# A change to a kernel

A Trainium2 kernel in raw Bass. Each change is traced through the code before it is run; then its result is given, and at the end why.

## The inputs

From the reference program:

~~~python
D_MODEL = 1024
BATCH = 1
SEQ = 512
DEPTH = 2
DEC_BATCH = 8
DEC_SEQ = 1
PAST_LEN = 1024
PAGE_SIZE = 128
N_EVEN = (DEPTH + 1) // 2
N_ODD = DEPTH // 2
POOL_WIDTH = D_MODEL // 2
POOL_GROUPS = 4
POOL_GROUP_DIM = POOL_WIDTH // POOL_GROUPS
POOL_WINDOWS = (2, 4, 8, 16)
POOL_STATE = max(POOL_WINDOWS) - 1
RET_HEADS = 4
RET_QK_DIM = 64
RET_V_DIM = (D_MODEL - POOL_WIDTH) // RET_HEADS
RET_CHUNK = 128
ROPE_BASE = 10000.0
RET_QK = RET_HEADS * RET_QK_DIM
RET_V = RET_HEADS * RET_V_DIM
AB_IN = POOL_WIDTH + 2 * RET_QK + 2 * RET_V
FOX_HEADS = 16
FOX_HEAD_DIM = D_MODEL // FOX_HEADS
FOX_BLOCK = 128
FOX_IN = 3 * D_MODEL + FOX_HEADS
N_MEM = 256
MEM_HEADS = 4
MEM_HEAD_DIM = D_MODEL // MEM_HEADS
N_GROUPS = 4
EXPERTS_PER_GROUP = 4
N_EXPERTS = N_GROUPS * EXPERTS_PER_GROUP
EXPERT_HIDDEN = D_MODEL // 4
TOP_K_FINE = 2
DEEPNORM_ALPHA = (2 * DEPTH) ** 0.25
DEEPNORM_BETA = (8 * DEPTH) ** -0.25
LN_EPS = 1e-5
kernel_name = 'hybrid_pool_retention_fox_hmoe_step'
~~~

## The kernel

This version passes the check below. Parts that the changes do not touch are left out, as marked.

~~~python
from contextlib import ExitStack
import numpy as np
import concourse.bass as bass
from concourse import mybir
P = 128
D = 1024
KT = D // P
SEQ = 512
NS = 8
T = SEQ + NS
HALF = T // 2
NCH = SEQ // P
# ... lines 13 to 27 left out
PHASES = [("ab_in", 16, "wide"), ("kv0", 16, "mem"), ("ab_o", 8, "halved"), ("mq0", 8, "halved"), ("mo0", 8, "halved"),
          ("kv1", 16, "late"), ("fox_in", 24, "seven"), ("fox_o", 8, "halved"), ("mq1", 8, "halved"), ("mo1", 8, "halved")]
def groups_of(kind, tiles):
    if kind == "late":
        return [(m, 0) for m in range(EARLY, tiles)]
# ... lines 33 to 39 stand in the diff
def evac_engine(name, m, h):
    if name in ("kv0", "kv1") or name == "ab_in" and m >= 12:
# ... lines 42 to 48 stand in the diff
    return name == "kv0" or name == "ab_in" and pos >= 24
BESIDE = [("ab_in", pos) for pos in range(24, 32)] + [("kv0", pos) for pos in range(16)]
class Projections:
    def __init__(self):
        self.start, self.block0, self.seq = {}, {}, []
        nb = 0
        for name, tiles, kind in PHASES:
            self.start[name], self.block0[name] = len(self.seq), nb
            self.seq += [(name, m, h) for m, h in groups_of(kind, tiles)]
            nb += tiles // 2
        self.blocks = nb
        self.bank, self.prev, last = [], [], {}
# ... lines 61 to 67 stand in the diff
            last[b] = g
        first = self.block0["kv1"]
        self.slot = [None if first <= n < first + EARLY // 2 else n % RING for n in range(nb)]
        self.count = []
        n = {"A": 0, "V": 0}
        for name, m, h in self.seq:
            e = evac_engine(name, m, h)
            n[e] += 1
            self.count.append((e, n[e]))
    def groups(self, name):
        s = self.start[name]
        return [(g, m, h) for g, (nm, m, h) in enumerate(self.seq) if nm == name]
# ... lines 80 to 98 left out
        self.start, self.count = {}, []
# ... lines 100 to 108 left out
ROUTER = {"router_acc": ("parts0", "parts1", "logits", "ranks", "rows"),
          "router_out": ("coarse", "fine", "masks", "gate", "onehots0", "onehots1", "rows", "scales", "overflow"),
          "router_act": ("parts0", "parts1", "coarse", "fine", "gates")}
def ln_parts(q, part=1):
    return q + 1 + q // 4 + (part if q % 4 == 3 else 0) if q >= 0 else 0
PROJ = Projections()
# ... lines 115 to 117 left out
    def put(name, a):
        a = np.asarray(a, np.float32)
        full = np.zeros((P, a.shape[1]), np.float32)
        full[:a.shape[0]] = a
        at[name] = (sum(x.shape[1] for x in c), a.shape[1])
        c.append(full)
# ... lines 124 to 136 left out
    pos = np.concatenate([np.arange(SEQ), np.full(NS, 1024)]).astype(f)
# ... lines 138 to 181 left out
def build(nc, a, o):
# ... lines 183 to 190 left out
    with ctx:
# ... lines 192 to 194 left out
        def S(name):
            if name not in sems:
                sems[name] = ctx.enter_context(nc.semaphore(name))
            return sems[name]
        W = sb("W", [P, 8, 2048])
        X = sb("X", [P, KT, T])
        BIG = sb("BIG", [P, 2 * KT * T])
        O = sb("O", [P, KT, T])
        TMP = sb("TMP", [P, KT, T])
        TOK = sb("TOK", [P, NT * D])
        MKV = sb("MKV", [P, 4 * D])
        CS = sb("CS", [P, CONST.shape[1]])
        PRM = sb("PRM", [P, 104])
        EX = sb("EX", [P, 1040])
# ... lines 209 to 217 left out
        def bank(i, n=1):
            return PS[:, i * 512:(i + n) * 512]
# ... lines 220 to 222 left out
        def view(t, start, *dims):
            n = int(np.prod(dims))
            flat = t[:, start:start + n]
            if len(dims) == 1:
                return flat
            names = "abcd"[:len(dims)]
            return flat.rearrange(f"p ({' '.join(names)}) -> p {' '.join(names)}", **dict(zip(names[1:], dims[1:])))
        def bc(ap, axis, n):
            return ap.unsqueeze(axis).to_broadcast(list(ap.shape[:axis]) + [n] + list(ap.shape[axis:]))
        TMPF = TMP[:, :, :].rearrange("p a b -> p (a b)")
        OF = O[:, :, :].rearrange("p a b -> p (a b)")
        HT_ = view(BIG, 0, 16, T)
# ... lines 235 to 237 left out
        U = view(TMPF, 0, 4, 536)
        ROPE_T = view(TMPF, 2144, 2, HALF)
        QDEC = view(TMPF, 2664, 2, SEQ)
        W1 = view(MKV, 0, 4, 536)
        W2 = view(MKV, 2144, 3, 536)
# ... lines 243 to 305 left out
        def page(quad, j):
            slot = (4, 6, 0)[quad] + j // 2
# ... lines 308 to 310 left out
        Wl = [W[:, s, :].rearrange("p (k n) -> p k n", k=KT) for s in range(6)]
# ... lines 312 to 315 left out
        def routed(l, name, step):
            steps = ROUTER[name]
            return S(name), len(steps) * l + steps.index(step) + 1
        def wait_evac(eng, count):
            e, n = count
            eng.wait_ge(S("proj_A" if e == "A" else "proj_V"), n)
        def wait_out(eng, name, half=None, tiles=range(24)):
            av, vv = PROJ.out(name, half, tiles)
            if av:
                eng.wait_ge(S("proj_A"), av)
            if vv:
                eng.wait_ge(S("proj_V"), vv)
        def wait_tr(eng, name, i=None):
            n = dict((x[0], x[1]) for x in TRANSPOSES)[name]
            last = {}
            for j in range(n if i is None else i + 1):
                e, c = TR.out(name, j)
# ... lines 333 to 347 stand in the diff
        KV_IN = view(BIG, 4096, KT, NMEM)
        KV_W = [view(BIG, at, KT, BW) for at in (0, 2048, 6144)]
        KV_BANK = (3, 0, 1, 3, 0, 1)
        KV_OUT = [view(MKV, NMEM * g, NMEM) for g in range(4)] + [EX[:, NMEM * g:NMEM * (g + 1)] for g in range(2)]
# ... lines 352 to 357 left out
        def arrived(n):
            s_ = PROJ.slot[n]
            c = sum(1 for k in range(n + 1) if PROJ.slot[k] == s_)
            return S(f"w_in{s_}"), 16 * c
# ... lines 362 to 383 left out
        def _(sp):
            def load(n):
                name = [p[0] for p in PHASES if PROJ.block0[p[0]] <= n][-1]
                prev = PROJ.before(n)
                if prev is not None:
                    if n >= FIRST1 and prev < FIRST1:
                        sp.wait_ge(*gu_done(0, FIXED - 2))
                    else:
                        sp.wait_ge(S("proj_acc"), PROJ.released(prev))
                s_, _ = arrived(n)
                sp.dma_start(W[:, PROJ.slot[n], :], w_src[name][n - PROJ.block0[name]]).then_inc(s_, 16)
# ... lines 395 to 404 left out
            def value_quad(i):
                if i >= 3:
                    sp.wait_ge(S("pv"), i - 2)
                elif i == 2:
                    sp.wait_ge(S("proj_acc"), max(PROJ.released(n) for n in range(FOX_IN, FOX_IN + 12) if PROJ.slot[n] < 2))
# ... lines 410 to 415 left out
            def memory_values(l, s_):
                for j in range(4):
                    dst = sample(j).rearrange("p (c n) -> p c n", c=2)
                    sp.dma_start(dst, a["cache_mem_v"][l, 4 * s_ + j].rearrange("(c p) n -> p c n", p=P)).then_inc(S("samples"), 16)
            def fixed_gu(l, r):
                for part in range(4):
                    if r == 0:
                        sp.wait_ge(S("proj_acc"), PROJ.released(PROJ.block0[f"mo{l}"] + part))
                    sp.dma_start(GU_FIXED[r % 2][part], a["moe_w_gu"][l, part // 2, 2 * r + part % 2]).then_inc(S(f"fixed_gu{r % 2}"), 16)
            def fixed_dn(l, r):
                for part in range(2):
                    sp.dma_start(DN_FIXED[part], a["moe_w_down"][l, 2 * r + part]).then_inc(S("fixed_dn"), 16)
            for l in range(2):
                if l == 0:
                    half = KT // 2 * BW
                    sp.dma_start(X[:, 0:4, 0:HALF], a["x"][:, 0, 0:4]).then_inc(S("ld_first"), 16)
                    sp.dma_start(W[:, 0, 0:half], w_src["ab_in"][0][:, 0:half]).then_inc(S("ld_first"), 16)
                    sp.dma_start(X[:, 4:8, 0:HALF], a["x"][:, 0, 4:8]).then_inc(S("ld_x0"), 16)
                    sp.dma_start(W[:, 0, half:2 * half], w_src["ab_in"][0][:, half:2 * half]).then_inc(S("w_in0"), 16)
                    sp.dma_start(X[:, :, HALF:T], a["x"][:, 1]).then_inc(S("ld_x1"), 16)
# ... lines 436 to 507 left out
            for dst, src in ((LNG, a["ln_g"]), (LNB, a["ln_b"])):
                sp.dma_start(dst, src[1, 2:3, :].to_broadcast([P, D])).then_inc(S("ld_ln"), 16)
# ... lines 510 to 515 left out
        def _(pe):
            def mm(out, lhsT, rhs, start=True, stop=True, **kw):
                return nc.tensor.matmul(out, lhsT, rhs, start=start, stop=stop, **kw)
            def group(name, pos, src, n=HALF):
                g, m, h = PROJ.groups(name)[pos]
                if g:
                    pe.wait_ge(*arrived(PROJ.block0[name] + m // 2))
                else:
                    pe.wait_ge(S("ld_first"), 32)
                if PROJ.prev[g] is not None:
                    wait_evac(pe, PROJ.count[PROJ.prev[g]])
                w = Wl[PROJ.slot[PROJ.block0[name] + m // 2]]
                b = bank(PROJ.bank[g])
                for k in range(KT):
                    if g == 0 and k == KT // 2:
                        pe.wait_ge(S("ld_x0"), 16)
# ... lines 532 to 537 left out
                last.then_inc(S("proj_acc"), 1)
            def proj(name, src, ready, hooks={}, n=HALF, until=None):
                for pos, (g, m, h) in list(enumerate(PROJ.groups(name)))[:until]:
                    ready(m, h, pos)
# ... lines 542 to 550 stand in the diff
                        last = mm(out, lhs[:, k, :], rhs[:, k, :], start and k == 0, k == 3, skip_group_check=True)
                    return last
# ... lines 553 to 577 stand in the diff
            done = [0]
            def beside(n):
                for name, pos in BESIDE[done[0]:done[0] + n]:
                    if name == "ab_in":
# ... lines 582 to 632 left out
            def windows():
# ... lines 634 to 638 left out
            def rotate(r):
                wait_out(pe, "ab_in", r % 2, [4 + r // 2])
                if r >= 2:
                    pe.wait_ge(S("rope_used"), r - 1)
                mm(bank(6 + r % 2)[:, 0:HALF], cst("rot"), HT_[:, r // 2, (r % 2) * HALF:(r % 2 + 1) * HALF]).then_inc(S("rope_acc"), 1)
            def mix_pool(g):
                pe.wait_ge(S("pool_diff"), 1)
                for u in (2 * g, 2 * g + 1):
                    if u >= 2:
                        pe.wait_ge(S("pool_out"), u - 1)
                    mm(bank(4 + u % 2)[:, 0:HALF], POOLW[:, u // 2, :], DIFF[:, u // 2, (u % 2) * HALF:(u % 2 + 1) * HALF]).then_inc(S("pool_acc"), 1)
            def key_rows(c):
                if c == 0:
                    pe.wait_ge(S("pool_out"), 8)
                    pe.wait_ge(S("rope_out"), 8)
                transposes("ab_k", c, [(f * P, HT_[:, 2 + f, c * P:(c + 1) * P]) for f in range(2)])
            def value_rows(c):
                transposes("ab_v", c, [(f * P, HT_[:, 4 + f, c * P:(c + 1) * P]) for f in range(4)])
            def both(*steps):
# ... lines 658 to 668 stand in the diff
            value_rows(1)
            beside(1)
# ... lines 671 to 673 left out
            transposes("ab_s", 0, [(f * P, HT_[:, 2 + f, SEQ:T]) for f in range(2)])
            transposes("ab_s", 1, [(f * P, HT_[:, 4 + f, SEQ:T]) for f in range(4)])
# ... lines 676 to 738 left out
            for l in range(2):
                if l == 1:
                    proj("kv1", MEMT[1], lambda m, h, pos: pe.wait_ge(S("ld_mem"), 48 + 8 * EARLY) if pos == 0 else None,
# ... lines 742 to 768 left out
                    def new_logits():
                        wait_out(pe, "fox_in", None, range(16))
                        pe.wait_ge(S("qk_out"), 1)
                        for s_ in range(2):
                            for f in range(KT):
                                for j in range(4):
                                    b = 4 * s_ + j
                                    mm(bank(4)[32 * j:32 * j + 16, s_:s_ + 1], QBLK[:, b, f * 16:(f + 1) * 16], HT_[:, 8 + f, SEQ + b:SEQ + b + 1],
                                       f == 0, f == KT - 1)
                        for j in range(4):
                            last = mm(bank(4)[32 * j:32 * j + 16, 2:4], ident16[:, 0:16], FZ[:, SEQ + j:T:4])
# ... lines 780 to 787 stand in the diff
                    to_rows("fv", TMP, range(NCH))
                    for g in range(2):
                        transposes("fvs", g, [(f * P, TMP[:, 4 * g + f, SEQ:T]) for f in range(4)])
# ... lines 791 to 845 left out
                    hooks = {2: lambda: (flip_pages(0), flip_pages(1)), 4: lambda: (flip_pages(2), flip_pages(3)),
# ... lines 847 to 926 left out
                hooks = {1: lambda: sample_keys(0), 9: lambda: sample_keys(1), 13: flip_sample}
# ... lines 928 to 950 left out
                def early_keys(n):
                    if l == 1:
                        return
                    for u in range(halves[0], halves[0] + n):
                        g, part = divmod(u, 2)
# ... lines 956 to 1053 left out
        def _(dve):
            V = nc.vector
            steps = [0]
            def link(ins):
                steps[0] += 1
                ins.then_inc(S("dve_step"), 1)
                dve.wait_ge(S("dve_step"), steps[0])
            def evac(name, put, hooks={}, until=None):
                for pos, (g, m, h) in list(enumerate(PROJ.groups(name)))[:until]:
                    if evac_engine(name, m, h) == "V":
                        dve.wait_ge(S("proj_acc"), g + 1)
# ... lines 1065 to 1070 stand in the diff
            def ln_cent(q, h, name):
                x = X[:, :, h * HALF:(h + 1) * HALF]
                wait_out(dve, name, h)
# ... lines 1074 to 1077 left out
                V.tensor_tensor(x, x, bc(bank(6)[:, 0:HALF], 1, KT), ALU.subtract).then_inc(S("ln_cent"), 1)
# ... lines 1079 to 1085 left out
            def ln_last_cent(q):
                dve.wait_ge(S("ln_mean"), q + 1)
                for a in range(2):
                    x = X[:, 4 * a:4 * a + 4, HALF:T]
                    V.tensor_tensor(x, x, bc(bank(6)[:, 0:HALF], 1, 4), ALU.subtract).then_inc(S("ln_cent"), 1)
# ... lines 1091 to 1109 left out
            def ln_sum_squares(q, h):
                dve.wait_ge(S("ln_sq"), ln_parts(q))
                V.tensor_reduce(XSUM, TMP[:, :, h * HALF:(h + 1) * HALF].rearrange("p k n -> p n k"), AX.X, ALU.add).then_inc(S("ln_sum"), 1)
# ... lines 1113 to 1132 left out
            def spread_queries():
                wait_out(dve, "fox_in", None, range(8))
# ... lines 1135 to 1143 left out
            def forget_log():
                dve.wait_ge(S("f_ln"), 2)
                V.scalar_tensor_tensor(FZ, FZ, 0.0, FA, ALU.min, ALU.subtract).then_inc(S("logf"), 1)
# ... lines 1147 to 1159 left out
            def past_logits(n):
                s_, g = divmod(n, 2)
                dve.wait_ge(S("qk"), 4 * (n + 1))
                V.scalar_tensor_tensor(LGX[:, s_, g * 512:(g + 1) * 512], bank(4 + n), 0.125, CUM[:, s_, g * 512:(g + 1) * 512],
                                       ALU.mult, ALU.subtract).then_inc(S("qk_out"), 1)
# ... lines 1165 to 1168 left out
            def past_max():
# ... lines 1170 to 1175 left out
                V.tensor_tensor(DN, LNEW, MX, ALU.subtract).then_inc(S("s_max"), 1)
# ... lines 1177 to 1194 left out
            def spread_queries_m(l):
                wait_out(dve, f"mq{l}")
                V.tensor_copy(QM[:, :, 0:32:9], HT_[:, 0:8:2, SEQ:T].rearrange("p f b -> p b f"))
                V.tensor_copy(QM[:, :, 4:32:9], HT_[:, 1:8:2, SEQ:T].rearrange("p f b -> p b f")).then_inc(S("qm"), 1)
# ... lines 1199 to 1211 left out
                put_sample(bank(6), s_)
            V.memset(bank(0, 8), 0.0).then_inc(S("ps_zero"), 1)
# ... lines 1214 to 1222 stand in the diff
                dve.wait_ge(S("ld_const"), 16)
                V.tensor_copy(IDENT_B, ident)
# ... lines 1225 to 1247 stand in the diff
                dve.wait_ge(S("rope_acc"), r + 1)
                wait_out(dve, "ab_in", r % 2, [4 + r // 2])
                V.tensor_tensor(ROPE_T[:, r % 2, :], bank(6 + r % 2)[:, 0:HALF], cst("sin")[:, hc], ALU.mult).then_inc(S("rope_used"), 1)
                link(V.tensor_tensor(x, x, cst("cos")[:, hc], ALU.mult))
                dve.wait_ge(S("rope_used"), r + 1)
                V.tensor_tensor(x, x, ROPE_T[:, r % 2, :], ALU.add).then_inc(S("rope_out"), 1)
            def key_rows(c):
# ... lines 1255 to 1260 stand in the diff
                    V.tensor_tensor(QDEC[:, q, :].rearrange("p (c i) -> p c i", c=NCH), HT_[:, q, 0:SEQ].rearrange("p (c i) -> p c i", c=NCH),
                                           bc(cst("qdec")[:, q * P:(q + 1) * P], 1, NCH), ALU.mult)
                for odd in range(2):
# ... lines 1264 to 1272 stand in the diff
                dve.wait_ge(S("ret_sc"), c + 1)
                for odd in range(2):
# ... lines 1275 to 1295 left out
            for u in range(9):
                if u < 8:
                    x = RO[:, u // 2, (u % 2) * HALF:(u % 2 + 1) * HALF]
                    dve.wait_ge(S("hn_mean"), u + 1)
                    V.tensor_tensor(x, x, bank(4 + u % 2)[:, 0:HALF], ALU.subtract).then_inc(S("hn_cent"), 1)
                if u >= 1:
# ... lines 1302 to 1307 left out
                    V.scalar_tensor_tensor(x, x, PRM[:, 100 + v // 2:101 + v // 2], HT_[:, 8 + v // 2, (v % 2) * HALF:(v % 2 + 1) * HALF],
                                           ALU.mult, ALU.mult).then_inc(S("hn_out"), 1)
            evac("ab_o", residual, ln_hooks(0, "ab_o", 0, 8, 10, 12))
# ... lines 1311 to 1376 stand in the diff
                    for v in range(34):
                        if v < 32:
# ... lines 1379 to 1446 left out
                V.tensor_tensor(CE, C4, bc(CM, 2, 4), ALU.subtract).then_inc(S("router_out"), 1)
# ... lines 1448 to 1454 left out
                V.tensor_tensor(F2, F2, F1, ALU.subtract).then_inc(S("router_out"), 1)
# ... lines 1456 to 1504 left out
                for c in range(2):
                    part = slice(c * NT, (c + 1) * NT)
# ... lines 1507 to 1579 left out
                def row(n, k):
                    t = ORDER[n]
                    w = P if t < NCH else NS
                    return SM[0:w, 720 + 4 * t + k:721 + 4 * t + k]
                def add_second(n):
# ... lines 1585 to 1589 left out
                    V.tensor_scalar(row(n, 1), row(n, 0), -1.0 / D, None, ALU.mult).then_inc(S("z_mv"), 1)
# ... lines 1591 to 1593 left out
                def scale_rows(n):
# ... lines 1595 to 1600 left out
                    V.scalar_tensor_tensor(z, z, row(n, 2), LNB[0:w, :], ALU.mult, ALU.add).then_inc(S("z_rows"), 1)
# ... lines 1602 to 1609 left out
        def _(act):
            A = nc.scalar
            def copy(out, in_, scale=None):
                if scale is None:
                    return A.activation(out, in_, ACT.Copy)
                return A.activation(out, in_, ACT.Copy, scale=scale)
            def put_out(name, pos, put):
                g, m, h = PROJ.groups(name)[pos]
                if evac_engine(name, m, h) == "A":
                    act.wait_ge(S("proj_acc"), g + 1)
                    put(m, h, bank(PROJ.bank[g])).then_inc(S("proj_A"), 1)
            def evac(name, put, hooks={}, until=None):
                for pos in range(len(PROJ.groups(name)))[:until]:
                    put_out(name, pos, put)
                    if pos in hooks:
                        hooks[pos]()
# ... lines 1626 to 1636 left out
            def ln_square(q, h):
                act.wait_ge(S("ln_cent"), ln_parts(q))
                A.activation(TMP[:, :, h * HALF:(h + 1) * HALF], X[:, :, h * HALF:(h + 1) * HALF], ACT.Square).then_inc(S("ln_sq"), 1)
            def ln_last_square(q):
                for a in range(2):
                    act.wait_ge(S("ln_cent"), ln_parts(q, a))
                    A.activation(TMP[:, 4 * a:4 * a + 4, HALF:T], X[:, 4 * a:4 * a + 4, HALF:T], ACT.Square).then_inc(S("ln_sq"), 1)
            def ln_last_finish(q, between):
                act.wait_ge(S("ln_var"), q + 1)
                act.wait_ge(S("ln_norm"), ln_parts(q - 1))
                A.activation(SD, bank(7)[:, 0:HALF], ACT.Sqrt, bias=cst("eps")).then_inc(S("ln_sd"), 1)
                between()
                p0 = (q // 4 * 3 + 1) * KT
                for k in range(5):
                    act.wait_ge(S("ln_norm"), ln_parts(q, k // 4))
                    x = X[:, k, HALF:T]
                    A.activation(x, x, ACT.Identity, scale=PRM[:, p0 + k:p0 + k + 1], bias=PRM[:, 48 + p0 + k:49 + p0 + k]).then_inc(S("ln_out"), 1)
            def ln_finish(q, h, between=None):
# ... lines 1655 to 1657 left out
                A.activation(SD, bank(7)[:, 0:HALF], ACT.Sqrt, bias=cst("eps")).then_inc(S("ln_sd"), 1)
# ... lines 1659 to 1661 left out
                p0 = ((q // 4) * 3 + (q % 4) // 2) * KT
                for k in range(KT):
                    x = X[:, k, h * HALF:(h + 1) * HALF]
# ... lines 1665 to 1670 stand in the diff
            totals = {}
            act.wait_ge(S("ld_x1"), 16)
            act.dma_start(PRM[:, :], a["prm"]).then_inc(S("ld_prm"), 16)
            act.dma_start(STATE_POOL, a["state_pool"][0].rearrange("b t c -> (b t) c")).then_inc(S("ld_pool"), 16)
            act.dma_start(W[:, 7, 0:512], a["pool_w"]).then_inc(S("ld_pool"), 16)
# ... lines 1676 to 1683 left out
            def put_abin(m, h, src):
# ... lines 1685 to 1687 left out
            def load_memory():
                act.dma_start(MEMT[0], a["mem"]).then_inc(S("ld_mem"), 16)
            def store_pool():
                wait_out(act, "ab_in", None, range(4))
                store(o["pool_new"], U[:, :, 16 + SEQ - 15:16 + T], "st_early")
            def mix_pool(g):
                act.wait_ge(S("ld_prm"), 64)
                for u in (2 * g, 2 * g + 1):
                    act.wait_ge(S("pool_acc"), u + 1)
                    A.activation(O[:, u // 2, (u % 2) * HALF:(u % 2 + 1) * HALF], bank(4 + u % 2)[:, 0:HALF], ACT.Copy,
# ... lines 1698 to 1705 stand in the diff
            beside(1)
            value_rows(2)
            value_rows(3)
            beside(1)
            tr("ab_s", 0, lambda src: copy(KVS[0:NS, 0:256], src[0:NS, 0:256], 0.125))
            tr("ab_s", 1, lambda src: copy(KVS[0:NS, 256:768], src[0:NS, :]))
            for c in range(NCH):
                beside(1)
                act.wait_ge(S("ret_o"), c + 1)
                for odd in range(2):
                    copy(RO[:, odd::2, c * P:(c + 1) * P], bank(7 - 4 * odd)[:, 0:256].rearrange("p (h i) -> p h i", h=2)).then_inc(S("ret_o_out"), 1)
# ... lines 1717 to 1723 left out
            for odd in range(2):
                copy(RO[:, odd::2, SEQ:T], bank(3)[:, 0:4 * NS].rearrange("p (h b o) -> p h b o", h=2, o=2)[:, :, :, odd]).then_inc(S("rs_o_out"), 1)
            beside(2)
            for u in range(8):
# ... lines 1728 to 1732 left out
                A.activation(HN[:, u % 2, 0, :], RO[:, u // 2, (u % 2) * HALF:(u % 2 + 1) * HALF], ACT.Square).then_inc(S("hn_sq"), 1)
                beside(1)
                act.wait_ge(S("hn_var"), u + 1)
                A.activation(HN[:, u % 2, 1, :], bank(6 + u % 2)[:, 0:HALF], ACT.Sqrt, bias=cst("eps")).then_inc(S("hn_sd"), 1)
# ... lines 1737 to 1739 left out
            for l in range(2):
                qi = 4 * l
                if l == 1:
                    def forget():
                        act.wait_ge(S("ld_prm"), 64)
                        for h in range(2):
                            act.wait_ge(S("f_acc"), h + 1)
                            A.activation(FZ[:, h * HALF:(h + 1) * HALF], bank(6 + h)[0:16, 0:HALF], ACT.Identity, bias=BF).then_inc(S("fz"), 1)
                    def forget_exp():
                        act.wait_ge(S("f_abs"), 1)
                        A.activation(FA, FA, ACT.Exp, scale=-1.0).then_inc(S("f_ln"), 1)
                        act.wait_ge(S("f_ln"), 1)
                        A.activation(FA, FA, ACT.Ln, bias=cst("one")[0:16, :]).then_inc(S("f_ln"), 1)
                    def forget_rows():
                        act.wait_ge(S("logf_rows"), 1)
                        copy(LROW[:, 0:NCH, :], bank(6)[:, 0:64].rearrange("p (t h) -> p t h", t=NCH))
                        copy(LROW[0:NS, NCH, :], bank(6)[0:NS, 64:80]).then_inc(S("logf_out"), 1)
                        act.wait_ge(S("logf_out"), 1)
                        store(o["logf"][0:SEQ].rearrange("(t p) h -> p t h", p=P), LROW[:, 0:NCH, :], "st_logf")
                        store(o["logf"][SEQ:T], LROW[0:NS, NCH, :], "st_logf")
                    def put_fox(m, h, src):
# ... lines 1761 to 1772 stand in the diff
                        if b == 2:
                            forget_rows()
                    act.wait_ge(S("c_parts"), 1)
                    act.dma_start(C3[32:48, :], C_MID).then_inc(S("ld_c3"), 16)
                    act.dma_start(C3[64:80, :], C_LOW).then_inc(S("ld_c3"), 16)
                    wait_out(act, "fox_in")
                    store(o["fox_k"], HT_[:, 8:16, :], "st_fk")
# ... lines 1780 to 1788 left out
                    def past_exp(s_):
                        act.wait_ge(S("s_max"), 2)
                        A.activation(LGX[:, s_, :], LGX[:, s_, :], ACT.Exp, bias=SQ[:, 3, s_:s_ + 1], accum_out=SQ[:, 5, s_:s_ + 1]).then_inc(S("s_weights"), 1)
                    def new_exp():
                        act.wait_ge(S("s_max"), 2)
                        A.activation(SQ[:, 6, :], SQ[:, 4, :], ACT.Exp).then_inc(S("s_weights"), 1)
                    def put_flipped(g):
                        act.wait_ge(S("st_fvs"), 16)
                        act.wait_ge(S("s_turn"), g + 2)
                        copy(PTX[:, g // 2, (g % 2) * 4:(g % 2) * 4 + 4, :], bank(2 + g % 2).rearrange("p (c r) -> p c r", c=4)).then_inc(S("s_turned"), 1)
# ... lines 1799 to 1841 left out
                def put_flipped_m():
                    act.wait_ge(S("s_turn"), 5 * l + 1)
                    copy(PTM, bank(3).rearrange("p (s c r) -> p s c r", s=2, c=2)).then_inc(S("s_turned"), 1)
                for u in range(19):
# ... lines 1846 to 1851 left out
                    if u >= 3:
# ... lines 1853 to 1857 left out
                        copy(MPT[:, h % 2, :, qt * P:(qt + 1) * P], bank(4 + v % 2)[:, 0:256].rearrange("p (k i) -> p k i", k=2)).then_inc(S("ma_te"), 1)
# ... lines 1859 to 2006 left out
        def _(pool):
# ... lines 2008 to 2028 left out
                def link(ins):
                    gate_steps[0] += 1
                    ins.then_inc(S("gate_step"), 1)
                    pool.wait_ge(S("gate_step"), gate_steps[0])
# ... lines 2033 to 2163 left out
~~~

## The check

Each version is built for the chip and then run in the instruction-level simulator with its race detector on. The run must end, and the outputs must be finite and agree with the reference within bounds. A version can fail by a data race, a semaphore race, a deadlock, NaN or inf, wrong values, a read of memory that it has not written, or a refusal by the build. The simulator fills memory that was never written with NaN and refuses most reads of bytes that still belong to an earlier tile. The race detector takes semaphore waits and drains, with what follows from them, as order. Queue order serves between TensorE's matmuls and transposes, except in the row-tile case below; on another engine it does not order a compute instruction's write after an earlier compute instruction's read, whatever the distance. It also counts as data races, when nothing orders them, two engines on one PSUM bank and 32-partition quadrant, reads included; two matmuls from different row tiles of one tiling mode into one bank and quadrant; and two Pool instructions in which different Q7 cores both read or both write the same 16 partitions, the cores being counted from each operand's start partition. A wait on an engine's compute instruction covers its earlier compute instructions. Most reads of SBUF or PSUM bytes last written under another tensor's name are refused, padding included.

## Change 1, to the kernel above

~~~diff
--- before.py
+++ after.py
@@ -33,7 +33,8 @@
     if kind == "seven":
         return [(0, 0), (0, 1), (1, 0), (1, 1)] + [(2 * b + m, h) for b in range(1, tiles // 2) for m, h in ((0, 0), (1, 1), (1, 0), (0, 1))]
     if kind == "wide":
-        return [(m, h) for m in range(tiles) for h in range(2)]
+        ends = [[(m, h) for m in tile for h in range(2)] for tile in (range(2), range(12, tiles))]
+        return ends[0] + [(2 * b + m, h) for b in range(1, 6) for m, h in ((0, 0), (1, 1), (1, 0), (0, 1))] + ends[1]
     if kind == "halved":
         return [(m, h) for h in range(2) for m in range(tiles)]
     return [(m, 0) for m in range(tiles)]
@@ -42,7 +43,7 @@
         return "A"
     if name in ("ab_o", "mo0", "mo1", "fox_o"):
         return "V"
-    if name == "fox_in" and m >= 2:
+    if name in ("ab_in", "fox_in") and m >= 2:
         return "A" if (m % 2, h) == (0, 0) else "V"
     return "A" if (m + h) % 2 == 0 else "V"
 def beside_retention(name, pos):
@@ -61,7 +62,7 @@
         for g, (name, m, h) in enumerate(self.seq):
             pos = g - self.start[name]
             b = pos % 2 if beside_retention(name, pos) else pos % 4
-            if name == "fox_in" and pos >= 4:
+            if name == "fox_in" and pos >= 4 or name == "ab_in" and 4 <= pos < 24:
                 b = (3 * (pos // 4 % 2), 2, 1, 2)[pos % 4]
             self.bank.append(b)
             self.prev.append(last.get(b))
@@ -333,15 +334,21 @@
                 last[e] = c
             for e, c in last.items():
                 eng.wait_ge(S("tr_" + e), c)
-        XT_ = view(TOK, 0, 3, 4, HALF)
-        TX1, TX2, TX3, TX4 = XT_[:, 0], XT_[:, 1], XT_[:, 2], view(MKV, 0, 4, HALF)
-        S1, S2, S3, S4 = [view(MKV, 4 * HALF + 512 * j, 4, P) for j in range(4)]
-        P1S, U2S, U3S = [view(MKV, 4 * HALF + 2048 + HALF * j, HALF) for j in range(3)]
+        def x_sums(start, fourth):
+            x = view(TOK, start, 3, 4, HALF)
+            return x[:, 0], x[:, 1], x[:, 2], fourth
+        X_SUMS = {"ab_in": x_sums(1024, view(W[:, 7, 512:2048], 0, 4, HALF)), "fox_in": x_sums(0, view(MKV, 0, 4, HALF))}
+        W_SUMS = {"ab_in": [view(W[:, 5, :], 512 * j, 4, P) for j in range(4)],
+                  "fox_in": [view(MKV, 4 * HALF + 512 * j, 4, P) for j in range(4)]}
+        PARTIAL = {"ab_in": [view(EX, HALF * j, HALF) for j in range(3)],
+                   "fox_in": [view(MKV, 4 * HALF + 2048 + HALF * j, HALF) for j in range(3)]}
         X11, X12 = X[:, 0:4, 0:HALF], X[:, 0:4, HALF:T]
         X21, X22 = X[:, 4:8, 0:HALF], X[:, 4:8, HALF:T]
-        SEVEN = range(1, 12)
-        def quarters(b):
-            w = Wl[PROJ.slot[PROJ.block0["fox_in"] + b]]
+        SEVEN = {"ab_in": range(1, 6), "fox_in": range(1, 12)}
+        def nth(name, b):
+            return b + (len(SEVEN["ab_in"]) if name == "fox_in" else 0)
+        def quarters(name, b):
+            w = Wl[PROJ.slot[PROJ.block0[name] + b]]
             return w[:, 0:4, 0:P], w[:, 4:8, 0:P], w[:, 0:4, P:2 * P], w[:, 4:8, P:2 * P]
         block = ctx.enter_context(nc.Block())
         FIRST1 = PROJ.block0["kv1"] + EARLY // 2
@@ -542,9 +549,12 @@
                     group(name, pos, src, n)
                     if pos in hooks:
                         hooks[pos]()
-            def seven(b, hooks):
-                g0 = PROJ.start["fox_in"] + 4 * b
-                a11, a12, a21, a22 = quarters(b)
+            def seven(name, b, hooks):
+                g0 = PROJ.start[name] + 4 * b
+                TX1, TX2, TX3, TX4 = X_SUMS[name]
+                S1, S2, S3, S4 = W_SUMS[name]
+                o = nth(name, b)
+                a11, a12, a21, a22 = quarters(name, b)
                 c0, c2, c1, _ = [bank(PROJ.bank[g0 + j])[:, 0:HALF] for j in range(4)]
                 def product(out, lhs, rhs, start):
                     for k in range(4):
@@ -553,25 +563,25 @@
                 def after(pos):
                     if pos in hooks:
                         hooks[pos]()
-                pe.wait_ge(*arrived(PROJ.block0["fox_in"] + b))
+                pe.wait_ge(*arrived(PROJ.block0[name] + b))
                 wait_evac(pe, PROJ.count[PROJ.prev[g0]])
                 product(c0, a11, X11, True).then_inc(S("seven_acc"), 1)
-                pe.wait_ge(S("seven_s"), 4 * b - 2)
+                pe.wait_ge(S("seven_s"), 4 * o - 2)
                 wait_evac(pe, PROJ.count[PROJ.prev[g0 + 2]])
                 product(c1, S2, TX2, True).then_inc(S("seven_acc"), 1)
-                pe.wait_ge(S("seven_A"), b)
+                pe.wait_ge(S("seven_A"), o)
                 product(c0, a12, X21, False).then_inc(S("proj_acc"), 1)
                 after(4 * b)
-                pe.wait_ge(S("seven_s"), 4 * b - 1)
-                pe.wait_ge(S("seven_V"), 2 * b - 1)
+                pe.wait_ge(S("seven_s"), 4 * o - 1)
+                pe.wait_ge(S("seven_V"), 2 * o - 1)
                 product(c1, S3, TX3, False).then_inc(S("seven_acc"), 1)
                 wait_evac(pe, PROJ.count[PROJ.prev[g0 + 1]])
                 product(c2, S1, TX1, True).then_inc(S("proj_acc"), 1)
                 after(4 * b + 1)
-                pe.wait_ge(S("seven_V"), 2 * b)
+                pe.wait_ge(S("seven_V"), 2 * o)
                 product(c1, a22, TX4, False).then_inc(S("proj_acc"), 1)
                 after(4 * b + 2)
-                pe.wait_ge(S("seven_s"), 4 * b)
+                pe.wait_ge(S("seven_s"), 4 * o)
                 wait_evac(pe, PROJ.count[g0 + 1])
                 product(c2, S4, X22, False).then_inc(S("proj_acc"), 1)
                 after(4 * b + 3)
@@ -658,11 +668,13 @@
                 for f in steps:
                     f()
             pe.wait_ge(S("ps_zero"), 1)
-            proj("ab_in", X, lambda m, h, pos: pe.wait_ge(S("ld_x1"), 16) if pos == 1 else None,
-                 {7: windows, 10: lambda: rotate(0), 11: lambda: rotate(1), 12: lambda: rotate(2), 13: lambda: both(lambda: rotate(3), lambda: mix_pool(0)),
-                  14: lambda: both(lambda: rotate(4), lambda: mix_pool(1)), 15: lambda: both(lambda: rotate(5), lambda: mix_pool(2)),
-                  16: lambda: both(lambda: mix_pool(3)), 17: lambda: rotate(6), 18: lambda: rotate(7),
-                  20: lambda: key_rows(0), 21: lambda: key_rows(1), 22: lambda: key_rows(2), 23: lambda: key_rows(3)}, until=24)
+            hooks = {7: windows, 11: lambda: rotate(0), 13: lambda: both(lambda: rotate(1), lambda: rotate(2)), 14: lambda: rotate(3),
+                     15: lambda: both(lambda: rotate(4), lambda: mix_pool(0)), 16: lambda: mix_pool(1),
+                     17: lambda: both(lambda: rotate(5), lambda: rotate(6), lambda: mix_pool(2)), 18: lambda: both(lambda: rotate(7), lambda: mix_pool(3)),
+                     20: lambda: key_rows(0), 21: lambda: key_rows(1), 22: lambda: key_rows(2), 23: lambda: key_rows(3)}
+            proj("ab_in", X, lambda m, h, pos: pe.wait_ge(S("ld_x1"), 16) if pos == 1 else None, hooks, until=4)
+            for b in SEVEN["ab_in"]:
+                seven("ab_in", b, hooks)
             beside(1)
             wait_out(pe, "ab_in", None, range(12))
             value_rows(0)
@@ -780,8 +792,8 @@
                         last.then_inc(S("new_acc"), 1)
                     hooks = {1: forget, 8: logf_rows, 36: new_logits, **{17 + 2 * i: lambda i=i: key_quad(i) for i in range(16)}}
                     proj("fox_in", X, lambda m, h, pos: None, hooks, until=4)
-                    for b in SEVEN:
-                        seven(b, hooks)
+                    for b in SEVEN["fox_in"]:
+                        seven("fox_in", b, hooks)
                     wait_out(pe, "fox_in")
                     pe.wait_ge(S("new_out"), 1)
                     pe.wait_ge(S("qk_out"), 2)
@@ -1065,6 +1077,56 @@
                         put(m, h, bank(PROJ.bank[g])).then_inc(S("proj_V"), 1)
                     if pos in hooks:
                         hooks[pos]()
+            def x_sums(name):
+                TX1, TX2, TX3, _ = X_SUMS[name]
+                link(V.tensor_tensor(TX1, X12, X11, ALU.subtract))
+                link(V.tensor_tensor(TX2, X22, TX1, ALU.subtract))
+                link(V.tensor_tensor(TX3, X22, X12, ALU.subtract))
+            def fourth_sum(name):
+                link(V.tensor_tensor(X_SUMS[name][3], X21, X_SUMS[name][1], ALU.subtract))
+            def weight_sum(name, b, j):
+                a11, a12, a21, a22 = quarters(name, b)
+                S1, S2, S3, S4 = W_SUMS[name]
+                if j == 0:
+                    dve.wait_ge(*arrived(PROJ.block0[name] + b))
+                elif j != 2:
+                    dve.wait_ge(S("seven_s"), 4 * nth(name, b) - (3 if j == 1 else 2))
+                out, x, y, op = ((S1, a21, a22, ALU.add), (S2, S1, a11, ALU.subtract),
+                                 (S3, a11, a21, ALU.subtract), (S4, a12, S2, ALU.subtract))[j]
+                V.tensor_tensor(out, x, y, op).then_inc(S("seven_s"), 1)
+            def seven(name, b, row, hooks):
+                g0 = PROJ.start[name] + 4 * b
+                o = nth(name, b)
+                P1S, U2S, U3S = PARTIAL[name]
+                c0, c2, c1, _ = [bank(PROJ.bank[g0 + j])[:, 0:HALF] for j in range(4)]
+                def put(j, src, part):
+                    g, m, h = PROJ.groups(name)[4 * b + j]
+                    dve.wait_ge(S("proj_acc"), g + 1)
+                    V.tensor_tensor(row(m, h), src, part, ALU.add).then_inc(S("proj_V"), 1)
+                def after(pos):
+                    if pos in hooks:
+                        hooks[pos]()
+                dve.wait_ge(S("seven_acc"), 3 * o - 1)
+                dve.wait_ge(S("seven_A"), o)
+                if b > 1:
+                    wait_evac(dve, PROJ.count[g0 - 1])
+                V.tensor_tensor(U2S, c1, P1S, ALU.add).then_inc(S("seven_V"), 1)
+                after(4 * b)
+                dve.wait_ge(S("seven_acc"), 3 * o)
+                V.tensor_tensor(U3S, c1, P1S, ALU.add).then_inc(S("seven_V"), 1)
+                dve.wait_ge(S("seven_V"), 2 * o)
+                put(1, c2, U3S)
+                after(4 * b + 1)
+                if b + 1 in SEVEN[name]:
+                    dve.wait_ge(S("seven_s"), 4 * o)
+                    for j in range(3):
+                        weight_sum(name, b + 1, j)
+                put(2, c1, P1S)
+                after(4 * b + 2)
+                put(3, c2, U2S)
+                if b + 1 in SEVEN[name]:
+                    weight_sum(name, b + 1, 3)
+                after(4 * b + 3)
             def residual(m, h, src):
                 x = X[:, m, h * HALF:(h + 1) * HALF]
                 return V.scalar_tensor_tensor(x, x, ALPHA, src[:, 0:HALF], ALU.mult, ALU.add)
@@ -1214,9 +1276,10 @@
             V.memset(QPAIR, 0.0)
             link(V.memset(QM, 0.0))
             V.memset(U[:, :, 0:16], 0.0).then_inc(S("u_pad"), 1)
+            def abin_row(m, h):
+                return U[:, m, 16 + h * HALF:16 + (h + 1) * HALF] if m < 4 else HT_[:, m - 4, h * HALF:(h + 1) * HALF]
             def put_abin(m, h, src):
-                dst = U[:, m, 16 + h * HALF:16 + (h + 1) * HALF] if m < 4 else HT_[:, m - 4, h * HALF:(h + 1) * HALF]
-                return V.tensor_copy(dst, src[:, 0:HALF])
+                return V.tensor_copy(abin_row(m, h), src[:, 0:HALF])
             e_ = 16 + SEQ
             sums = [W1[:, 0], W2[:, 0], W1[:, 2], W2[:, 2]]
             def tables():
@@ -1225,23 +1288,27 @@
                 V.tensor_copy(CAUSAL_B, cst("causal"))
                 V.tensor_copy(SEL_B, cst("stack3", 96))
                 V.memset(C3, 0.0)
-            def window_sums():
-                wait_out(dve, "ab_in", None, range(4))
-                dve.wait_ge(S("u_pad"), 1)
-                link(V.tensor_tensor(W1[:, :, 1:e_], U[:, :, 1:e_], U[:, :, 0:e_ - 1], ALU.add))
-                link(V.tensor_tensor(W2[:, :, 3:e_], W1[:, 1:4, 3:e_], W1[:, 1:4, 1:e_ - 2], ALU.add))
-                link(V.tensor_tensor(W1[:, 2:4, 7:e_], W2[:, 1:3, 7:e_], W2[:, 1:3, 3:e_ - 4], ALU.add))
-                link(V.tensor_tensor(W2[:, 2, 15:e_], W1[:, 3, 15:e_], W1[:, 3, 7:e_ - 8], ALU.add))
-            def differences():
+            def window_sum(step):
+                if step == 0:
+                    wait_out(dve, "ab_in", None, range(4))
+                    dve.wait_ge(S("u_pad"), 1)
+                    link(V.tensor_tensor(W1[:, :, 1:e_], U[:, :, 1:e_], U[:, :, 0:e_ - 1], ALU.add))
+                elif step == 1:
+                    link(V.tensor_tensor(W2[:, :, 3:e_], W1[:, 1:4, 3:e_], W1[:, 1:4, 1:e_ - 2], ALU.add))
+                else:
+                    link(V.tensor_tensor(W1[:, 2:4, 7:e_], W2[:, 1:3, 7:e_], W2[:, 1:3, 3:e_ - 4], ALU.add))
+                    link(V.tensor_tensor(W2[:, 2, 15:e_], W1[:, 3, 15:e_], W1[:, 3, 7:e_ - 8], ALU.add))
+            def differences(groups):
                 dve.wait_ge(S("win_acc"), 1)
-                for g in range(4):
+                for g in groups:
                     w = 2 ** (g + 1)
                     V.scalar_tensor_tensor(DIFF[:, g, 16:SEQ], sums[g][:, 32:e_], 1.0 / w, U[:, g, 32:e_], ALU.mult, ALU.subtract)
                     link(V.tensor_tensor(DIFF[:, g, 0:16], sums[g][:, 16:32], cst("rcount")[:, 16 * g:16 * g + 16], ALU.mult))
                     V.tensor_tensor(DIFF[:, g, 0:16], DIFF[:, g, 0:16], U[:, g, 16:32], ALU.subtract)
                     link(V.tensor_tensor(DIFF[:, g, SEQ:T], bank(4)[:, g * NS:(g + 1) * NS], U[:, g, e_:16 + T], ALU.add))
                     last = V.scalar_tensor_tensor(DIFF[:, g, SEQ:T], DIFF[:, g, SEQ:T], 1.0 / w, U[:, g, e_:16 + T], ALU.mult, ALU.subtract)
-                last.then_inc(S("pool_diff"), 1)
+                if g == 3:
+                    last.then_inc(S("pool_diff"), 1)
             def rotate(r):
                 hc = slice((r % 2) * HALF, (r % 2 + 1) * HALF)
                 x = HT_[:, r // 2, hc]
@@ -1255,6 +1322,9 @@
                 g = TR.start["ab_k"] + c
                 dve.wait_ge(S("tr_acc"), g + 1)
                 V.tensor_tensor(K_TOK[:, c, :], bank(4 + g % 2)[:, 0:256], cst("kdec"), ALU.mult).then_inc(S("tr_V"), 1)
+            def both(*steps):
+                for f in steps:
+                    f()
             def decayed_queries():
                 dve.wait_ge(S("rope_out"), 8)
                 for q in range(2):
@@ -1264,9 +1334,22 @@
                     rows = slice(64 * odd, 64 * odd + 64)
                     last = V.tensor_copy(QPAIR[rows, :, :, odd], HT_[rows, 0:2, SEQ:T])
                 last.then_inc(S("ret_qdec"), 1)
-            evac("ab_in", put_abin, {5: tables, 8: window_sums, 9: differences, 11: lambda: rotate(0), 12: lambda: rotate(1), 13: lambda: rotate(2),
-                                     14: lambda: rotate(3), 15: lambda: rotate(4), 16: lambda: rotate(5), 18: lambda: rotate(6), 19: lambda: rotate(7),
-                                     20: decayed_queries, 21: lambda: key_rows(0), 22: lambda: key_rows(1), 23: lambda: key_rows(2), 24: lambda: key_rows(3)})
+            dve.wait_ge(S("ld_first"), 32)
+            dve.wait_ge(S("ld_x0"), 16)
+            dve.wait_ge(S("ld_x1"), 16)
+            x_sums("ab_in")
+            evac("ab_in", put_abin, until=3)
+            fourth_sum("ab_in")
+            for j in range(4):
+                weight_sum("ab_in", 1, j)
+            g0 = PROJ.start["ab_in"]
+            assert [evac_engine(*PROJ.seq[g0 + n]) for n in range(4)] == ["A", "V", "V", "A"]
+            hooks = {5: tables, 8: lambda: window_sum(0), 9: lambda: window_sum(1), 10: lambda: window_sum(2), 12: lambda: differences((0, 1)),
+                     13: lambda: differences((2, 3)), 14: lambda: both(lambda: rotate(0), lambda: rotate(1)), 15: lambda: both(lambda: rotate(2), lambda: rotate(3)),
+                     16: lambda: rotate(4), 18: lambda: both(lambda: rotate(5), lambda: rotate(6)), 19: lambda: rotate(7),
+                     20: decayed_queries, 21: lambda: key_rows(0), 22: lambda: key_rows(1), 23: lambda: both(lambda: key_rows(2), lambda: key_rows(3))}
+            for b in SEVEN["ab_in"]:
+                seven("ab_in", b, abin_row, hooks)
             wait_tr(dve, "ab_s")
             V.tensor_tensor(KDIAG[0:NS], bc(KVS[0:NS, 0:256], 1, NS), bc(ident[0:NS, 0:NS], 2, 256), ALU.mult).then_inc(S("kdiag"), 1)
             for c in range(NCH):
@@ -1311,66 +1394,24 @@
             for l in range(2):
                 qi = 4 * l
                 if l == 1:
+                    def fox_row(m, h):
+                        return HT_[:, m, h * HALF:(h + 1) * HALF] if m < 16 else TMP[:, m - 16, h * HALF:(h + 1) * HALF]
                     def put_fox(m, h, src):
-                        dst = HT_[:, m, h * HALF:(h + 1) * HALF] if m < 16 else TMP[:, m - 16, h * HALF:(h + 1) * HALF]
-                        return V.tensor_copy(dst, src[:, 0:HALF])
+                        return V.tensor_copy(fox_row(m, h), src[:, 0:HALF])
                     wait_tr(dve, "z")
-                    link(V.tensor_tensor(TX1, X12, X11, ALU.subtract))
-                    link(V.tensor_tensor(TX2, X22, TX1, ALU.subtract))
-                    link(V.tensor_tensor(TX3, X22, X12, ALU.subtract))
-                    def weight_sum(b, j):
-                        a11, a12, a21, a22 = quarters(b)
-                        if j == 0:
-                            dve.wait_ge(*arrived(PROJ.block0["fox_in"] + b))
-                        elif j != 2:
-                            dve.wait_ge(S("seven_s"), 4 * b - (3 if j == 1 else 2))
-                        out, x, y, op = ((S1, a21, a22, ALU.add), (S2, S1, a11, ALU.subtract),
-                                         (S3, a11, a21, ALU.subtract), (S4, a12, S2, ALU.subtract))[j]
-                        V.tensor_tensor(out, x, y, op).then_inc(S("seven_s"), 1)
+                    x_sums("fox_in")
                     def fourth():
                         dve.wait_ge(S("st_mkv"), 48)
-                        link(V.tensor_tensor(TX4, X21, TX2, ALU.subtract))
+                        fourth_sum("fox_in")
                         for j in range(4):
-                            weight_sum(1, j)
-                    def seven(b, hooks):
-                        g0 = PROJ.start["fox_in"] + 4 * b
-                        c0, c2, c1, _ = [bank(PROJ.bank[g0 + j])[:, 0:HALF] for j in range(4)]
-                        def put(j, src, part):
-                            g, m, h = PROJ.groups("fox_in")[4 * b + j]
-                            dve.wait_ge(S("proj_acc"), g + 1)
-                            dst = HT_[:, m, h * HALF:(h + 1) * HALF] if m < 16 else TMP[:, m - 16, h * HALF:(h + 1) * HALF]
-                            V.tensor_tensor(dst, src, part, ALU.add).then_inc(S("proj_V"), 1)
-                        def after(pos):
-                            if pos in hooks:
-                                hooks[pos]()
-                        dve.wait_ge(S("seven_acc"), 3 * b - 1)
-                        dve.wait_ge(S("seven_A"), b)
-                        if b > 1:
-                            wait_evac(dve, PROJ.count[g0 - 1])
-                        V.tensor_tensor(U2S, c1, P1S, ALU.add).then_inc(S("seven_V"), 1)
-                        after(4 * b)
-                        dve.wait_ge(S("seven_acc"), 3 * b)
-                        V.tensor_tensor(U3S, c1, P1S, ALU.add).then_inc(S("seven_V"), 1)
-                        dve.wait_ge(S("seven_V"), 2 * b)
-                        put(1, c2, U3S)
-                        after(4 * b + 1)
-                        if b + 1 in SEVEN:
-                            dve.wait_ge(S("seven_s"), 4 * b)
-                            for j in range(3):
-                                weight_sum(b + 1, j)
-                        put(2, c1, P1S)
-                        after(4 * b + 2)
-                        put(3, c2, U2S)
-                        if b + 1 in SEVEN:
-                            weight_sum(b + 1, 3)
-                        after(4 * b + 3)
+                            weight_sum("fox_in", 1, j)
                     hooks = {3: forget_abs, 6: forget_log, 8: forget_sums, 12: clear_queries, 16: spread_queries,
                              26: lambda: past_sums(0), 27: lambda: past_sums(1), 29: lambda: past_logits(0), 33: lambda: past_logits(1),
                              38: new_logits, 41: lambda: past_logits(2), 47: lambda: past_logits(3)}
                     evac("fox_in", put_fox, hooks, until=4)
                     fourth()
-                    for b in SEVEN:
-                        seven(b, hooks)
+                    for b in SEVEN["fox_in"]:
+                        seven("fox_in", b, fox_row, hooks)
                     past_max()
                     sample_steps = {3: past_norm, 14: lambda: new_values(0), 16: lambda: pick(0), 17: lambda: out_fox(0),
                                     26: lambda: new_values(1), 28: lambda: pick(1), 29: lambda: out_fox(1)}
@@ -1665,6 +1706,12 @@
                     A.activation(x, x, ACT.Identity, scale=PRM[:, p0 + k:p0 + k + 1], bias=PRM[:, 48 + p0 + k:49 + p0 + k]).then_inc(S("ln_out"), 1)
             def ln_hooks(q, h, p0, p1):
                 return {p0: lambda: ln_square(q, h), p1: lambda: ln_finish(q, h)}
+            def partial(name, b):
+                g0 = PROJ.start[name] + 4 * b
+                act.wait_ge(S("seven_acc"), 3 * nth(name, b) - 2)
+                if b > 1:
+                    wait_evac(act, PROJ.count[g0 - 2])
+                copy(PARTIAL[name][0], bank(PROJ.bank[g0])[:, 0:HALF]).then_inc(S("seven_A"), 1)
             def store(dst, src, name="stored"):
                 act.dma_start(dst, src).then_inc(S(name), 16)
                 totals[name] = totals.get(name, 0) + 16
@@ -1698,8 +1745,14 @@
                                  scale=PRM[:, 96 + u // 2:97 + u // 2]).then_inc(S("pool_out"), 1)
             def value_rows(c):
                 tr("ab_v", c, lambda src: copy(V_TOK[:, c, :], src))
-            evac("ab_in", put_abin, {5: load_memory, 9: store_pool, 13: lambda: mix_pool(0), 14: lambda: mix_pool(1), 15: lambda: mix_pool(2),
-                                     16: lambda: mix_pool(3)}, until=24)
+            hooks = {5: load_memory, 9: store_pool, 15: lambda: mix_pool(0), 16: lambda: mix_pool(1), 17: lambda: mix_pool(2), 18: lambda: mix_pool(3)}
+            evac("ab_in", put_abin, until=4)
+            for b in SEVEN["ab_in"]:
+                partial("ab_in", b)
+                for pos in range(4 * b, 4 * b + 4):
+                    put_out("ab_in", pos, put_abin)
+                    if pos in hooks:
+                        hooks[pos]()
             beside(1)
             value_rows(0)
             value_rows(1)
@@ -1761,12 +1814,8 @@
                         return copy(HT_[:, m, h * HALF:(h + 1) * HALF] if m < 16 else TMP[:, m - 16, h * HALF:(h + 1) * HALF], src[:, 0:HALF])
                     evac("fox_in", put_fox, {1: forget}, until=4)
                     act.wait_ge(S("st_mkv"), 48)
-                    for b in SEVEN:
-                        g0 = PROJ.start["fox_in"] + 4 * b
-                        act.wait_ge(S("seven_acc"), 3 * b - 2)
-                        if b > 1:
-                            wait_evac(act, PROJ.count[g0 - 2])
-                        copy(P1S, bank(PROJ.bank[g0])[:, 0:HALF]).then_inc(S("seven_A"), 1)
+                    for b in SEVEN["fox_in"]:
+                        partial("fox_in", b)
                         if b == 1:
                             forget_exp()
                         put_out("fox_in", 4 * b, put_fox)
~~~

### Trace

Step 1. The diff in order.
- `groups_of("wide")`: `ab_in` keeps tiles 0-1 and 12-15 in pairs; blocks 1-5 get order (2b,0), (2b+1,1), (2b+1,0), (2b,1) at positions 4..23.
- `evac_engine`: for `ab_in` tiles 2-11, only (even m, h=0) goes to A.
- Banks: `ab_in` positions 4-23 use `(3 * (pos // 4 % 2), 2, 1, 2)`.
- Buffers: `X_SUMS`, `W_SUMS`, `PARTIAL` per phase; `ab_in` uses TOK from 1024, W slot 7 from 512, W slot 5 and EX. `nth` offsets fox_in by 5.
- PE `seven(name, b, hooks)`: semaphore values use `o = nth(name, b)`; hooks of `ab_in` are moved.
- DVE: `x_sums`, `fourth_sum`, `weight_sum`, `seven` are moved up and given a name; `window_sums` and `differences` are split; `rotate` hooks are regrouped.
- ACT: `partial`, and a per-block loop for `ab_in`.

Step 2. Order and engines. Position 0 is (0,0) A, 1 is (0,1) V, 2 is (1,0) V, 3 is (1,1) A, which matches the new assert. Block b has position 4b on A and the other three on V. Tiles 12-15 still return "A" by the earlier line. DVE therefore needs `until=3` only, and ACT takes position 3.

Step 3. Banks. Block 1 has 3, 2, 1, 2; block 2 has 0, 2, 1, 2; block 5 has 3, 2, 1, 2; position 24 takes bank 0. Does a `prev` go wrong? Position 4's `prev` is 3 (bank 3, A), 5's is 2, 6's is 1, 8's is 0, 24's is 16. The PE waits `wait_evac(pe, PROJ.count[PROJ.prev[g0]])` and the like before each `start=True`, so each bank is free when restarted. Position 7 reuses bank 2 without a start, after `wait_evac(pe, PROJ.count[g0 + 1])`, which is the intended accumulation.

Step 4. Counts. Each block makes 4 `seven_s`, 3 `seven_acc`, 1 `seven_A`, 2 `seven_V`. Five `ab_in` blocks leave 20, 15, 5, 10. The first fox block has o = 6: `seven_s` 22 for S1 and S2, `seven_acc` 16 for ACT, `seven_A` 6, `seven_V` 11. These continue exactly.

Step 5. Single-buffered sums. Does `weight_sum(b + 1, 0..2)` overwrite an operand still in use? DVE has passed `seven_acc` 3o (S2 and S3 products done) and `put(1)` (proj_acc of 4b+1, the S1 product), and waits `seven_s` 4o (its own S4 read of S2). S4 is rewritten after `put(3)`, whose proj_acc marks the S4 product. The order holds.

Step 6. New places. TOK 1024 + 3120 = 4144 of 5120, W slot 7 takes 512..1552 of 2048, W slot 5 takes 2048, EX takes 780 of 1040. Who else holds W slot 5, EX and TOK at that time is in lines left out (RING, K_TOK, MEMT, the state loads), so no verdict rests on that. Inputs are covered: DVE waits `ld_first`, `ld_x0`, `ld_x1` before `x_sums`, and `arrived` before `weight_sum` 0. Operands are legal: each sum has at most one PSUM input, as the Trainium skill's PSUM page requires of VectorE.

Step 7. `window_sum` at hooks 8, 9, 10. Step 0 needs tiles 0-3, that is positions 0-7; position 4 is on ACT, done after `partial(1)`, and 5-7 are on DVE earlier. `win_acc` comes from the PE's `windows` at 7. `differences((0, 1))` at 12 and `((2, 3))` at 13 end with `pool_diff` at g == 3, and a wait on it covers the earlier writes. This part can proceed.

Step 8. The rope hooks, with their tiles. `rotate(r)` on the PE needs tile 4 + r//2, half r%2. For r=0 that is position 8, r=1 position 11, r=2 position 10, r=3 position 9.
PE hook 11 is `rotate(0)`: it needs position 8 from ACT, whose proj_acc has already been issued for. It runs and raises `rope_acc` to 1.
PE hook 13 is `both(lambda: rotate(1), lambda: rotate(2))`. `rotate(1)` needs position 11 from DVE. To reach hook 13 the PE already waited `seven_V` 2·3 − 1 = 5, the U2S of block 3, which DVE issues after `put(3)` of block 2, so it runs.
`rotate(2)` then has `if r >= 2: pe.wait_ge(S("rope_used"), r - 1)`, a wait for `rope_used` ≥ 1.

Step 9. Can `rope_used` reach 1 at that point? The printed increment is in DVE's `rotate`: `ROPE_T[:, r % 2, :] ... .then_inc(S("rope_used"), 1)`. DVE's first call of it is in hook `14: lambda: both(lambda: rotate(0), lambda: rotate(1))`. In DVE's `seven` with b = 3 the sequence is:
- U2S, then `after(12)` (differences 0, 1);
- U3S, `put(1, c2, U3S)` waiting proj_acc ≥ 14, then `after(13)` (differences 2, 3);
- weight sums 0-2 of block 4;
- `put(2, c1, P1S)`, which does `dve.wait_ge(S("proj_acc"), g + 1)` with g = 14, so proj_acc ≥ 15;
- only then `after(14)`, the rotations.

On the PE with b = 3, proj_acc becomes 13 with c0, 14 with `product(c2, S1, TX1, True)`, then `after(4 * b + 1)` is hook 13. The product that makes it 15, `product(c1, a22, TX4, False).then_inc(S("proj_acc"), 1)`, stands after that hook.

So the PE waits at hook 13 for `rope_used` 1, DVE waits for proj_acc 15 before its first rotation, and each needs the other. A possible escape: another raise of proj_acc. `group` and `seven` on the PE raise it, both on the blocked queue. Another possibility: the PE running ahead past its wait. The skill's TensorE page allows only LDWEIGHTS to be pulled ahead; MATMULs keep program order, and the wait is issued in order. No escape appears. Before the change the PE's `rotate(2)` stood at 12 and DVE's `rotate(0)` at 11, so the value had been made.

Step 10. The remaining hooks, briefly. ACT has `mix_pool(0)` at 15 against the PE's 15; key rows at 20-23 pair with DVE's 21-23. None is reached, since block 3 never gets past its second output.

Step 11. Weighing. The cycle is fixed by program order and holds on every schedule. A race in TOK, EX or W slot 5 is only possible and rests on unseen lines. The arithmetic, banks and counts of the seven-product scheme are consistent, so wrong values are not what is met first. The forecast is a deadlock in block 3 of `ab_in`: the PE stuck on `rope_used` ≥ 1 and DVE on proj_acc ≥ 15.

Verdict before the run: it deadlocks (chance of passing: 3 in 100).

### Result

The version deadlocked.

~~~text
DeadlockException: Deadlock detected!
simulate(): machine quiescent with 33 timeline(s) still parked — deadlock:
  core 0 I-10865: parked on SemWait { wait: SyncWait { sync_type: semaphore, id: 111, ant_name: Some("pool_acc"), wait_mode: sem_ge_imm, wait_value: Some(1), wait_reg: None }, receive_overhead_ns: 8 }
  core 0 I-12365: parked on SemWait { wait: SyncWait { sync_type: semaphore, id: 194, ant_name: Some("router_out"), wait_mode: sem_ge_imm, wait_value: Some(4), wait_reg: None }, receive_overhead_ns: 35 }
  core 0 I-2356: parked on SemWait { wait: SyncWait { sync_type: semaphore, id: 148, ant_name: Some("rope_used"), wait_mode: sem_ge_imm, wait_value: Some(1), wait_reg: None }, receive_overhead_ns: 29 }
[cut]
~~~

## Trying a fix

Step 9 found this fault. The message's I-2356, parked on rope_used ≥ 1, is the PE's rotate(2) in hook 13. I-10865, on pool_acc ≥ 1, fits ACT's mix_pool(0), which the PE's unreached hook 15 must feed. Hook 14 is rotate(2)'s earliest safe place.

~~~diff
--- before.py
+++ after.py
@@ -669,5 +669,5 @@
                     f()
             pe.wait_ge(S("ps_zero"), 1)
-            hooks = {7: windows, 11: lambda: rotate(0), 13: lambda: both(lambda: rotate(1), lambda: rotate(2)), 14: lambda: rotate(3),
+            hooks = {7: windows, 11: lambda: rotate(0), 13: lambda: rotate(1), 14: lambda: both(lambda: rotate(2), lambda: rotate(3)),
                      15: lambda: both(lambda: rotate(4), lambda: mix_pool(0)), 16: lambda: mix_pool(1),
                      17: lambda: both(lambda: rotate(5), lambda: rotate(6), lambda: mix_pool(2)), 18: lambda: both(lambda: rotate(7), lambda: mix_pool(3)),
~~~

At hook 14 the PE has raised proj_acc to 15 and rope_acc to 2, so DVE can run rotate(0) and rotate(1) and free banks 6 and 7 for rotate(2) and rotate(3). The later waits also close: rope_used 3, 4, 5 and 6 come from DVE hooks 15, 15, 16 and 18. No count or space changes. The remaining risk is a hidden conflict over W slot 5, EX or TOK, whose other users are left out. Chance of passing: 80 in 100.

The patched version passed the check.

The pass confirms that moving the PE's `rotate(2)` to hook 14 removes the cycle, and that no further fault was hidden behind it in the simulator; the patched version was not run on a chip. The patch cures the fault. It gives up only the earlier issue of one rotation matmul, which now follows one more product. "Earliest safe place" holds for DVE's hooks as they stand: by the printed order, DVE's `rotate(0)` at hook 13 would also do (not run).

## Why change 1 failed

A semaphore wait can pass only if its producer reaches the increment without anything that stands behind that wait on the waiting queue. The code's own order decides this: each engine runs its hooks in line with its products or outputs, so no schedule gets round a cycle.

A chip would hang too: the Trainium skill's page on debugging hangs lists unsatisfiable semaphore waits as a cause.

The trace in hindsight. The forecast was right, and the cause is the real one. Step 9 decided it.

Step 10 is false in "None is reached". ACT puts out position 12, skips 13 to 15, which belong to DVE, and enters its hook 15; the printed wait for `pool_acc` 1 fits that.

Step 6 left the owners of W slot 5, EX and TOK to left-out lines, and its TOK size of 5120 needs `NT`, whose value is not printed. The patched version does not alter those buffers, so its pass settles that doubt, in the simulator, for the repaired order.

To carry over. When hooks on an in-order engine queue are moved to new positions, list for each wait inside a hook the position where the other engine makes the value, and check that the waiting engine's later increments are not needed to get there, directly or through a third engine.
